# A change to a kernel

A Trainium2 kernel in raw Bass. Each change is traced through the code before it is run; then its result is given, and at the end why.

## The inputs

From the reference program:

~~~python
D_MODEL = 1024
BATCH = 1
SEQ = 512
DEPTH = 1
PLE_DIM = 256
SB_HEADS = 8
SB_HEAD_DIM = 64
SB_BLOCK = 128
RET_HEADS = 8
RET_QK_DIM = 64
RET_V_DIM = 128
RET_CHUNK = 128
ROPE_BASE = 10000.0
D_FF = 2816
CONV_WIDTH = 3
EPS = 1e-6
SB_W = SB_HEADS * SB_HEAD_DIM
RET_QK_W = RET_HEADS * RET_QK_DIM
RET_V_W = RET_HEADS * RET_V_DIM
IN_SPLITS = (SB_W, SB_W, SB_W, RET_QK_W, RET_QK_W, RET_V_W, RET_V_W, D_MODEL, D_MODEL)
D_IN = SB_W * 3 + RET_QK_W * 2 + RET_V_W * 2 + D_MODEL * 2
kernel_name = "hybrid_stickbreak_retention_convglu_ple"
_drawn_inputs = setup_inputs
def setup_inputs(seed: int = 0) -> dict:
    key = jax.random.key(seed)
    ks = jax.random.split(key, 20)
    def nrm(k, shape, fan_in):
        return jax.random.normal(k, shape, jnp.float32) * (fan_in ** -0.5)
    def gain(k, shape):
        return 1.0 + 0.1 * jax.random.normal(k, shape, jnp.float32)
    L = DEPTH
    return {
        "x": jax.random.normal(ks[0], (BATCH, SEQ, D_MODEL), jnp.float32),
        "p": jax.random.normal(ks[1], (DEPTH, BATCH, SEQ, PLE_DIM), jnp.float32),
        "g_mix": gain(ks[2], (L, D_MODEL)),
        "w_in": nrm(ks[3], (L, D_MODEL, D_IN), D_MODEL),
        "sb_q_gain": gain(ks[4], (L, SB_HEADS, SB_HEAD_DIM)),
        "sb_k_gain": gain(ks[5], (L, SB_HEADS, SB_HEAD_DIM)),
        "ret_norm_gain": gain(ks[6], (L, RET_HEADS, RET_V_DIM)),
        "w_branch_sb": nrm(ks[7], (L, SB_W, D_MODEL), SB_W),
        "w_branch_ret": nrm(ks[8], (L, RET_V_W, D_MODEL), RET_V_W),
        "w_out": nrm(ks[9], (L, D_MODEL, D_MODEL), D_MODEL),
        "g_ffn": gain(ks[10], (L, D_MODEL)),
        "w_up": nrm(ks[11], (L, D_MODEL, 2 * D_FF), D_MODEL),
        "conv_w": nrm(ks[12], (L, CONV_WIDTH, D_FF), CONV_WIDTH),
        "conv_b": 0.02 * jax.random.normal(ks[13], (L, D_FF), jnp.float32),
        "w_down": nrm(ks[14], (L, D_FF, D_MODEL), D_FF),
        "g_ple": gain(ks[15], (L, D_MODEL)),
        "w_ple_gate": nrm(ks[16], (L, D_MODEL, D_MODEL), D_MODEL),
        "w_ple_proj": nrm(ks[17], (L, PLE_DIM, D_MODEL), PLE_DIM),
    }
def setup_inputs(seed=0):
    import zlib
    import numpy as np
    out = dict(_drawn_inputs(seed))
    spreads = {}
    factors = {'sb_q_gain': 3.773, 'sb_k_gain': 3.613, 'conv_b': 6.035, 'g_ple': 3.797}
    for name, (base, spread) in spreads.items():
        noise = np.random.default_rng([zlib.crc32(name.encode()), seed]).standard_normal(out[name].shape)
        drawn = base * np.exp(spread * noise) if base else spread * noise
        out[name] = __import__('jax').numpy.asarray(drawn.astype(out[name].dtype))
    for name, factor in factors.items():
        out[name] = (out[name] * factor).astype(out[name].dtype)
    return out
~~~

## The kernel

This version passes the check below. Parts that the changes do not touch are left out, as marked.

~~~python
from contextlib import ExitStack
import concourse.bass as bass
from concourse import mybir
F32 = mybir.dt.float32
F32R = mybir.dt.float32r
I32 = mybir.dt.int32
ALU = mybir.AluOpType
ACT = mybir.ActivationFunctionType
P = 128
SEQ = 512
D = 1024
KD = D // P
NT = SEQ // P
PAIRS = 4
FB = 2816 // P
PB = 256 // P
EPS = 1e-6
RING = 3
# ... lines 19 to 26 left out
UP0 = OUT0 + KD
DOWN0 = UP0 + 2 * FB
DOWN_K = (8, 8, 6)
DOWN_ORDER = [mt for p in range(3) for mt in ((2 * p, 1), (2 * p + 1, 1), (2 * p, 2), (2 * p + 1, 2),
# ... lines 31 to 37 stand in the diff
T_H, T_YR, T_YS = 0, 8, 16
T_SBQ, T_SBK, T_SBV = 20, 21, 22
T_RQ, T_RK, T_RV = 23, 24, 25
# ... lines 41 to 56 left out
A_RS, A_ACC, A_CONV, A_C, A_SQR, A_U = 8, 9, 10, 12, 13, 16
A_P = 14
A_S = (12, 5, 13, 6)
A_SNAP = 7
# ... lines 61 to 77 stand in the diff
          conv_w, conv_b, consts, decay, rope, outT):
    with ExitStack() as ctx:
        def sb(name, shape, dt):
            return ctx.enter_context(nc.sbuf_tensor(name, shape, dt))
        def sem(name):
            return ctx.enter_context(nc.semaphore(name))
        hi = sb("hi", [P, N_TILES, SEQ], F32R)
        lo = sb("lo", [P, N_TILES, SEQ], F32R)
        fs = sb("fs", [P, N_F32, SEQ], F32)
        fs_flat = fs[:, :, :].rearrange("p t n -> p (t n)")
        w_f = [sb(f"w_f{r}", [P, 8, P], F32) for r in range(RING)]
        hi_ring = sb("w_hi", [P, RING, 8, P], F32R)
# ... lines 90 to 96 stand in the diff
        rfac = sb("rfac", [P, 1], F32)
        gain = sb("gain", [P, N_GAIN, 1], F32)
        cw = sb("cw", [P, 4, FB, 1], F32)
        eps = sb("eps", [P, 1], F32)
        eps_sq = sb("eps_sq", [P, 1], F32)
        bank = [ctx.enter_context(nc.psum_tensor(f"dense{b}", [P, SEQ], F32)) for b in range(3)]
        z = ctx.enter_context(nc.psum_tensor("z", [P, 2, SEQ], F32))
        aty = ctx.enter_context(nc.psum_tensor("aty", [P, 3, SEQ], F32))
        misc, ybank = aty[:, 0, :], aty[:, 2, :]
        bank += [aty[:, 1, :], aty[:, 2, :]]
        s_wdma = [sem(f"s_wdma{r}") for r in range(RING)]
        s_whi, s_wlo, s_used = sem("s_whi"), sem("s_wlo"), sem("s_used")
        s_cst, s_gmix, s_gain, s_eps, s_cr = sem("s_cst"), sem("s_gmix"), sem("s_gain"), sem("s_eps"), sem("s_cr")
# ... lines 110 to 133 left out
        s_gate, s_sig, s_madd, s_mhi, s_mlo = sem("s_gate"), sem("s_sig"), sem("s_madd"), sem("s_mhi"), sem("s_mlo")
        s_read = sem("s_read")
        s_hsum, s_tsum, s_thi, s_tlo = sem("s_hsum"), sem("s_tsum"), sem("s_thi"), sem("s_tlo")
# ... lines 137 to 143 stand in the diff
        s_rst, s_rln, s_rrs = sem("s_rst"), sem("s_rln"), sem("s_rrs")
        s_achi, s_aclo = sem("s_achi"), sem("s_aclo")
        s_w1hi, s_w1lo = sem("s_w1hi"), sem("s_w1lo")
        s_qdup, s_rdup, s_zero = sem("s_qdup"), sem("s_rdup"), sem("s_zero")
        s_fsq, s_fsqlo, s_xvar, s_fvar = sem("s_fsq"), sem("s_fsqlo"), sem("s_xvar"), sem("s_fvar")
        s_halo, s_c0, s_c1, s_c2, s_gelu = sem("s_halo"), sem("s_c0"), sem("s_c1"), sem("s_c2"), sem("s_gelu")
        s_ghi, s_glo = sem("s_ghi"), sem("s_glo")
# ... lines 151 to 165 left out
        def read(tile):
            return tile - (OUT0 - 17)
# ... lines 168 to 191 left out
        def at_row(t, hd, kb):
            first = 10 * hd + (5, 0, 3, 9)[kb]
# ... lines 194 to 220 left out
        def quarter(t, row, col):
            return t[:, 4 * row:4 * row + 4, col * HALF:(col + 1) * HALF]
# ... lines 223 to 225 left out
            return tiles.rearrange("p t (u n) -> p t u n", u=2)
        def form(t, n):
            return h_quarter(t, 0, 1) if n == 3 else in_rows(t[:, T_FORM[n]:T_FORM[n] + 2, :])
# ... lines 229 to 242 stand in the diff
            return DOWN_K[DOWN_ORDER[c - DOWN0][1]]
        def down_banks(p):
            return ((0, 1), (3, 4))[p % 2]
        def down_first(p):
            return DOWN0 + 6 * p + (4 if p < 3 else 3)
        def down_rows(row):
            return mrev[:, :] if row else fs[:, A_DT, :]
# ... lines 250 to 255 left out
        def region(n):
            return (z[:, 0, 0:HALF], z[:, 1, 0:HALF], aty[:, 0, 0:HALF], aty[:, 1, 0:HALF])[n - 1]
# ... lines 258 to 267 left out
        def _(sp):
            def load(c, r, src, kt, first=False):
                if not first:
                    sp.wait_ge(s_wlo, c - 2)
                sp.dma_start(w_f[r][:, 0:kt, :], src).then_inc(s_wdma[r], 16)
            def load_x(i):
                sp.dma_start(fs[:, A_X + 2 * i:A_X + 2 * i + 2, :], xT[:, 2 * i:2 * i + 2, :]).then_inc(s_x[i], 16)
            load(0, 0, w_in[0], 8, first=True)
# ... lines 276 to 282 stand in the diff
                for hd in range(2):
                    sp.dma_start(fs[64 * hd:64 * hd + 64, A_FAC, :],
                                 decay[j][0, hd, :].partition_broadcast(64)).then_inc(s_dec, 16)
            for c in range(3, 8):
                load(c, c % RING, w_in[c], 8)
                if c == 6:
                    sp.wait_ge(s_stat, 2)
                    load_fac(0)
            def swap_halves(j, t):
                sp.wait_ge(s_evac, EVACS * j + 4 + t)
                if isinstance(j, int) and j == 0:
                    sp.wait_ge(*((s_a, 3), (s_tr, 3))[t])
                elif t == 1:
                    sp.wait_ge(s_rot, 2 * j + 1)
# ... lines 297 to 300 left out
            def double(tile, done):
                for hd in range(2):
                    sp.dma_start(by_head(hd)[other(hd), tile, :].bitcast(F32), by_head(hd)[own(hd), tile, :].bitcast(F32)).then_inc(done, 16)
            def double_rq(j):
                sp.wait_ge(s_rhi, 2 * j + 1)
                double(T_RQ, s_rdup)
            def double_sbq(j):
                sp.wait_ge(s_nhi, 2 * j + 1)
# ... lines 309 to 357 left out
            for n, (m, t) in enumerate(DOWN_ORDER):
                k0 = sum(DOWN_K[:t])
# ... lines 360 to 366 left out
            def store(m):
                sp.wait_ge(s_y, m + 1)
                sp.dma_start(outT[m], fs[:, A_X + m, :]).then_inc(s_out, 16)
# ... lines 370 to 381 left out
            sp.wait_ge(s_y, KD)
            sp.dma_start(outT[KD - 2], fs[:, A_X + KD - 2, :]).then_inc(s_out, 16)
            for half in range(2):
                cols = slice(half * SEQ // 2, (half + 1) * SEQ // 2)
                sp.wait_ge(s_y, KD + 1 + half)
                sp.dma_start(outT[KD - 1][:, cols], fs[:, A_X + KD - 1, cols]).then_inc(s_out, 16)
            sp.wait_ge(s_out, 16 * (KD + 1))
        @block.gpsimd
        def _(pool):
# ... lines 391 to 394 left out
            pool.dma_start(cw[:, 0:3, :, 0], conv_w).then_inc(s_cw, 16)
            pool.dma_start(cw[:, 3, :, 0], conv_b).then_inc(s_cw, 16)
            pool.wait_ge(s_xrs, 1)
            pool.wait_ge(s_hd, H_DVE)
            for n in H_ORDER[H_DVE:]:
                if n == H_ORDER[H_DVE + 2]:
# ... lines 401 to 406 stand in the diff
            def split3(out, w1, w0, x1, x0, start, stop, skip=False):
                mm(out, w1, x1, start=start, stop=False, skip_group_check=skip)
                mm(out, w1, x0, start=False, stop=False, skip_group_check=skip)
                return mm(out, w0, x1, start=False, stop=stop, skip_group_check=skip)
            def chunk(c, r, b, kt, tile0, hooks=None, k_first=0, last=True, before=None, halved=False, used=1):
                if halved:
                    pe.wait_ge(s_w1lo, 1)
                else:
                    pe.wait_ge(s_wlo, c + 1)
                out = bank[b][:, :]
                for k in range(kt):
                    if before and k in before:
                        pe.wait_ge(*before[k])
                    ins = split3(out, w_hi[r][:, k, :], w_lo[r][:, k, :], hi[:, tile0 + k, :],
                                 lo[:, tile0 + k, :], start=(k_first + k == 0), stop=(last and k == kt - 1))
                    if k == kt - 1:
                        ins.then_inc(s_used, used)
                    if hooks and k in hooks:
                        hooks[k]()
            def stat(w, src, done):
                return mm(misc, cst[:, w, :], fs[:, src, :], start=True, stop=True).then_inc(done, 1)
# ... lines 428 to 451 left out
            def heads_scores(i, w, x, cols, first_col=0):
                for (wp, xp), first, last in (((hi, hi), True, False), ((hi, lo), False, False),
                                              ((lo, hi), False, True)):
                    for hd in range(2):
                        rows = slice(64 * hd, 64 * hd + 64)
# ... lines 457 to 542 left out
            def r_v(j, hooks, before):
                c = SLOTS * j + 7
                pe.wait_ge(s_wlo, c + 2)
                for step in range(2 * KD):
                    k, half = step // 2, step % 2
                    if before and half == 0:
                        pe.wait_ge(*before[k])
                    for i in (2 * half, 2 * half + 1):
                        rows = slice(i * P, (i + 1) * P)
# ... lines 552 to 568 left out
            def front(j, prev, first_chunk, tail=False):
                def at(f, *a):
                    return lambda: f(*a)
                places = {(0, 1): at(r_scores, prev, 0), (0, 6): at(r_scores, prev, 1), (1, 0): at(r_values, prev, 0),
# ... lines 573 to 579 left out
            def back(j, prev):
                def at(f, *a):
                    return lambda: f(*a)
                if prev is None:
                    places = {(3, 2): at(sb_scores, j, 0), (3, 4): at(turn_v, 0, 2, (s_misc, 2)),
# ... lines 585 to 587 left out
                    first, skip = 7, 2
                else:
                    places = {(3, 3): at(turn_v, j, 2, (s_misc, 3 * j + 1)), (3, 4): at(sb_scores, j, 0),
# ... lines 591 to 594 left out
                    first, skip = 8, 1
# ... lines 596 to 628 left out
            def moving_h(row, col):
                return lambda t, k: quarter(t, row, col)[:, k, :]
# ... lines 631 to 634 left out
            def product(out, r, k0, moving, start):
                for k in range(4):
                    ins = split3(out, w_hi[r][:, k0 + k, :], w_lo[r][:, k0 + k, :], moving(hi, k), moving(lo, k),
                                 start=(start and k == 0), stop=(k == 3), skip=True)
                ins.then_inc(s_prod, 1)
# ... lines 640 to 652 left out
            for m in range(2, KD - 1):
                i, c = m - 2, MERGE0 + 4 * (m - 1)
                r1, r2, r3 = c % RING, (c + 1) % RING, (c + 2) % RING
# ... lines 656 to 672 left out
                pe.wait_ge(s_form, 5 * i + 5)
# ... lines 674 to 676 left out
                pe.wait_ge(s_read, 2 * m - 1)
                branch_a(c + 2, r3, 1, used=3)
                pe.wait_ge(s_read, 2 * m)
# ... lines 680 to 682 left out
            pe.wait_ge(s_read, 13)
            branch_b(OUT0 - 1, 1, 1)
            def tile(t, b, c, r, kt, tile0, **kw):
                pe.wait_ge(s_read, read(t) - 3)
# ... lines 687 to 698 left out
            def up(u, b, **kw):
                tile(UP0 + u, b, UP0 + u, b, KD, T_H, **kw)
            up(0, UP0 % 3, before={k: (s_relo, k + 1) for k in range(KD)})
            up(1, (UP0 + 1) % 3, hooks={1: lambda: stat_res(1)})
            def moving_uform(n):
                return lambda t, k: t[:, T_UFORM[n] + k // 2, (k % 2) * HALF:(k % 2 + 1) * HALF]
# ... lines 705 to 735 stand in the diff
            def moving_gform(n):
                if n == 3:
                    return moving_g(0, 1)
                return lambda t, k: t[:, T_GFORM[n] + k // 2, (k % 2) * HALF:(k % 2 + 1) * HALF]
            def down_plain(c, b, **kw):
                t = DOWN_ORDER[c - DOWN0][1]
                chunk(c, c % RING, b, DOWN_K[t], T_G + sum(DOWN_K[:t]), k_first=(0 if t == 1 else DOWN_K[1]),
                      last=(t == 2), **kw)
            def down_products(p):
                i, c = DOWN_I + p, down_first(p)
                r1, r2, r3 = c % RING, (c + 1) % RING, (c + 2) % RING
                top, bottom = (bank[b] for b in down_banks(p))
                pe.wait_ge(s_form, 5 * i + 1)
# ... lines 749 to 753 left out
                pe.wait_ge(s_form, 5 * i + 2)
                pe.wait_ge(s_gtlo, 4)
                product(region(2), r2, 0, moving_gform(1), True)
                pe.wait_ge(s_form, 5 * i + 3)
# ... lines 758 to 760 left out
                pe.wait_ge(s_form, 5 * i + 4)
# ... lines 762 to 765 left out
                pe.wait_ge(s_form, 5 * i + 5)
                pe.wait_ge(s_dcopy, 4 * p + 3)
                product(region(1), r2, 0, moving_gform(3), False)
            def down_pair(p):
                c, (top, bottom) = DOWN0 + 6 * p, down_banks(p)
                pe.wait_ge(s_read, read(DOWN0) - 3 if p < 2 else read(DOWN0 + 2 * p - 4))
# ... lines 772 to 805 left out
        def _(act):
# ... lines 807 to 818 left out
            def raw_square(p):
                if p == 3:
                    act.wait_ge(s_xacc, 1)
                rows = x_squares(p)
# ... lines 823 to 955 left out
            def sb_high(j, g):
                act.wait_ge(s_tr, 3 * j + g + 1)
                first = 0
# ... lines 959 to 1074 left out
            def raw_gate(n):
                act.wait_ge(s_used, GATE0 + n + 1)
                nc.scalar.copy(fs[:, A_SG[n // 2] + n % 2, :], bank[n % 3][:, :]).then_inc(s_gate, 1)
# ... lines 1078 to 1099 left out
            def high_form(n, done):
                act.wait_ge(s_tsum, done)
                nc.scalar.copy(form(hi, n), form_raw(n)).then_inc(s_thi, 1)
# ... lines 1103 to 1108 left out
                run(g, g, ACT.Sigmoid, s_sig)
            high(MERGE0 // 3, 1)
            def high_merged(m, ring):
# ... lines 1112 to 1118 stand in the diff
                act.wait_ge(s_wdma[r], 16 * (c // RING + 1))
                act.wait_ge(s_used, c - 1)
                nc.scalar.copy(w_hi[r][:, 4:8, :], w_f[r][:, 4:8, :]).then_inc(s_whi, 1)
            def high_behind(c, product, kt):
                act.wait_ge(s_wdma[c % RING], 16 * (c // RING + 1))
                act.wait_ge(s_prod, product)
                nc.scalar.copy(w_hi[c % RING][:, 0:kt, :], w_f[c % RING][:, 0:kt, :]).then_inc(s_whi, 1)
            def first_forms(i, c):
                act.wait_ge(s_used, c - 1)
                high_weight_form(i, 1, 1, (c + 1) % RING, 0)
                high_last_quarter(c + 1)
            def plain_gate(t):
                act.wait_ge(s_used, MERGE0 + t + 1)
# ... lines 1132 to 1142 left out
            for m in range(2, KD - 1):
                i, c = m - 2, MERGE0 + 4 * (m - 1)
                r1, r2, r3 = c % RING, (c + 1) % RING, (c + 2) % RING
                act.wait_ge(s_used, c)
                high_weight_form(i, 2, 3, r3, 4)
                act.wait_ge(s_prod, 7 * i + 1)
# ... lines 1149 to 1152 left out
                nc.scalar.copy(p1_copy(), region(1)).then_inc(s_snap, 1)
# ... lines 1154 to 1201 left out
            def conv(f):
                act.wait_ge(s_read, read(UP0 + 2 * f))
                run(fs[:, A_C, :], fs_flat[:, A_CONV * SEQ + 2:A_CONV * SEQ + 2 + SEQ], ACT.Identity, s_c0,
                    scale=cw[:, 2, f, :], bias=cw[:, 3, f, :])
            def gelu(f):
                act.wait_ge(s_c2, f + 1)
                run(fs[:, A_C, :], fs[:, A_C, :], ACT.Gelu_apprx_tanh, s_gelu)
            def high_g(f):
                act.wait_ge(s_read, read(UP0 + 2 * f + 1))
                nc.scalar.copy(hi[:, T_G + f, :], fs[:, A_U, :]).then_inc(s_ghi, 1)
# ... lines 1212 to 1230 left out
            def up_ahead(c):
                high(c // RING, c % RING)
            def up_step(f, forms=None, behind=None):
                c = UP0 + 2 * f
                high_g(f - 1)
                up_ahead(c + 3)
                if forms:
                    forms()
                conv(f)
                if behind:
                    behind()
# ... lines 1242 to 1275 stand in the diff
            def first_wholes():
                act.wait_ge(s_aclo, 1)
                whole_h(9, 0, 0, 1)
            def second_wholes():
                act.wait_ge(s_utlo, 1)
                whole_h(14, 1, 0, 0)
                act.wait_ge(s_utlo, 2)
# ... lines 1283 to 1289 left out
            up_step(2, second_wholes)
            high_uform(4, 0, 14, 5)
            high_uform(3, 1, 13, 6)
            high_uform(2, 1, 17, 7)
# ... lines 1294 to 1301 stand in the diff
                act.wait_ge(s_gsum, 8 * part + 3)
                nc.scalar.copy(hi[:, T_GFORM[1] + part, :], fs[:, a, :]).then_inc(s_gthi, 1)
                act.wait_ge(s_gsum, 8 * part + 5)
                nc.scalar.copy(g_part(hi, 0, 1, part), two_halves(b)).then_inc(s_gthi, 1)
                up_step(19 + 2 * part)
# ... lines 1307 to 1314 left out
            act.wait_ge(s_used, DOWN0)
            for n, at in ((2, 0), (4, 2)):
                for part in range(2):
                    act.wait_ge(s_gsum, 8 * part + (6 if n == 2 else 8))
                    nc.scalar.copy(hi[:, T_GFORM[n] + part, :], fs[:, A_GF[part][at], :]).then_inc(s_gthi, 1)
            def down_weights(p):
                i, c = DOWN_I + p, down_first(p)
                r1, r2, r3 = c % RING, (c + 1) % RING, (c + 2) % RING
                high(c // RING, r1)
                first_forms(i, c)
                act.wait_ge(s_used, c)
                high_weight_form(i, 2, 3, r3, 0)
                if p:
                    act.wait_ge(s_read, read(DOWN0 + 2 * p - 1))
                act.wait_ge(s_prod, 7 * i + 1)
                nc.scalar.copy(down_half(0, 0), region(1)).then_inc(s_dcopy, 1)
                high_weight_form(i, 4, 4, r1, 0)
                act.wait_ge(s_prod, 7 * i + 3)
                nc.scalar.copy(down_half(1, 1), region(2)).then_inc(s_dcopy, 1)
                high_weight_form(i, 3, 2, r2, 0)
                act.wait_ge(s_prod, 7 * i + 4)
                nc.scalar.copy(down_half(0, 1), region(1)).then_inc(s_dcopy, 1)
# ... lines 1337 to 1382 left out
        def _(dve):
            def tt(out, a, b, op, done):
                return nc.vector.tensor_tensor(out, a, b, op).then_inc(done, 1)
            def stt(out, a, scalar, b, op0, op1, done):
                return nc.vector.scalar_tensor_tensor(out=out, in0=a, scalar=scalar, in1=b, op0=op0,
                                                      op1=op1).then_inc(done, 1)
# ... lines 1389 to 1399 left out
            def raw_sum(n):
# ... lines 1401 to 1403 left out
                if n < 3:
                    dve.wait_ge(s_xsq, n + 2)
                    rows = x_squares(n + 1)
# ... lines 1407 to 1576 left out
            def sb_low(j, g):
                dve.wait_ge(s_athi, 3 * j + g + 1)
                first = 0
# ... lines 1580 to 1586 left out
            def y_add(j):
                dve.wait_ge(s_ysmove, 32 * (j + 1))
                for hd in range(2):
                    rows = slice(64 * hd, 64 * hd + 64)
# ... lines 1591 to 1736 left out
            def low_first_weights(c):
                r = c % RING
                dve.wait_ge(s_whi, c + 1)
                tt(w_lo[r][:, :, :], w_f[r][:, :, :], w_hi[r][:, :, :], ALU.subtract, s_form)
            def weight_sums(i, c):
                r1, r2 = c % RING, (c + 1) % RING
                a11, a12 = w_f[r1][:, 0:4, :], w_f[r1][:, 4:8, :]
                a21, a22 = w_f[r2][:, 0:4, :], w_f[r2][:, 4:8, :]
                dve.wait_ge(s_wdma[r2], 16 * ((c + 1) // RING + 1))
                if i:
# ... lines 1747 to 1755 stand in the diff
                tt(w_lo[r][:, k0:k0 + 4, :], weight_form(n, i), w_hi[r][:, k0:k0 + 4, :], ALU.subtract, s_form)
            def low_last_quarter(c):
                r = c % RING
                dve.wait_ge(s_whi, c + 1)
                nc.vector.tensor_tensor(w_lo[r][:, 4:8, :], w_f[r][:, 4:8, :], w_hi[r][:, 4:8, :],
                                        ALU.subtract).then_inc(s_wlo, 2)
# ... lines 1762 to 1766 left out
            def branch(m, t, used, b, ring):
                g = fs[:, A_SG[ring] + t, :]
                dve.wait_ge(s_used, used)
                tt(g, bank[b][:, :], g, ALU.mult, s_read)
            def merge(m, ring):
                g0, g1 = fs[:, A_SG[ring], :], fs[:, A_SG[ring] + 1, :]
                dve.wait_ge(s_read, 2 * m + 2)
# ... lines 1774 to 1798 left out
            for m in range(2, KD - 1):
                i, c = m - 2, MERGE0 + 4 * (m - 1)
                r1, r2, r3 = c % RING, (c + 1) % RING, (c + 2) % RING
# ... lines 1802 to 1872 left out
            a_pad = fs_flat[:, A_CONV * SEQ:A_CONV * SEQ + SEQ + 2]
            cv, rs = fs[:, A_C, :], fs[:, A_RS, :]
            def gate_path(f, b):
                dve.wait_ge(s_used, UP0 + 2 * f + 1)
                tt(a_pad[:, 2:], bank[b][:, :], rs, ALU.mult, s_read)
            def convolve(f):
                dve.wait_ge(s_c0, f + 1)
                stt(cv, a_pad[:, 1:SEQ + 1], cw[:, 1, f, :], cv, ALU.mult, ALU.add, s_c1)
                dve.wait_ge(s_c1, f + 1)
                stt(cv, a_pad[:, 0:SEQ], cw[:, 0, f, :], cv, ALU.mult, ALU.add, s_c2)
            def gated(f, b):
                dve.wait_ge(s_used, UP0 + 2 * f + 2)
                dve.wait_ge(s_gelu, f + 1)
                tt(fs[:, A_U, :], bank[b][:, :], cv, ALU.mult, s_read)
            def low_g(f):
                u = fs[:, A_U, :]
                dve.wait_ge(s_ghi, f + 1)
                tt(lo[:, T_G + f, :], u, hi[:, T_G + f, :], ALU.subtract, s_glo)
            residual(7, 0, G_FFN, OUT0 + 8, (OUT0 + 7) % 3)
            low((UP0 + 2) // 3, (UP0 + 2) % 3)
            low_acc(1)
            nc.vector.memset(a_pad[:, 0:2], 0.0).then_inc(s_halo, 1)
            dve.wait_ge(s_halo, 1)
            low((UP0 + 3) // 3, (UP0 + 3) % 3)
# ... lines 1897 to 1935 stand in the diff
                c = UP0 + 2 * f
                up_ahead(c + 2)
                value(f - 1)
                if between:
                    between()
                low_g(f - 1)
                up_ahead(c + 3)
                gate_path(f, c % 3)
# ... lines 1944 to 1977 stand in the diff
                if done:
                    dve.wait_ge(s_usum, done)
                tt(fs[:, row, :], fs[:, x, :], fs[:, y, :], ALU.subtract, s_usum)
            def low_uform(n, part, row, done):
                dve.wait_ge(s_uthi, done)
                tt(lo[:, T_UFORM[n] + part, :], fs[:, row, :], hi[:, T_UFORM[n] + part, :], ALU.subtract, s_utlo)
# ... lines 1984 to 2001 left out
            up_step(1, first_forms_of_h, lambda: h_form(9, 13, 9, 5, 0))
            up_step(2, second_lows, third_lows)
            h_form(14, 14, 15, 6, 0)
            h_form(13, 17, 13, 7, 0)
            h_form(17, 17, 9, 0, 6)
            up_step(3, fourth_lows, lambda: h_form(9, 9, 17, 8, 0))
# ... lines 2008 to 2015 stand in the diff
                def first_wholes():
                    dve.wait_ge(s_glo, UP_BLOCKS[-1])
# ... lines 2018 to 2049 left out
            dve.wait_ge(s_glo, FB)
# ... lines 2051 to 2103 left out
            def down_weights(p):
                i, c = DOWN_I + p, down_first(p)
                r1, r2, r3 = c % RING, (c + 1) % RING, (c + 2) % RING
# ... lines 2107 to 2181 left out
def _constants(np):
    i = np.arange(P)
    consts = np.zeros((P, N_CONST, P), np.float32)
# ... lines 2185 to 2195 left out
    half = i % 32
# ... lines 2197 to 2201 left out
def kernel(**inputs):
# ... lines 2203 to 2214 left out
    consts, decay, rope = _constants(np)
# ... lines 2216 to 2231 left out
    for name, value in laid.items():
        value = np.ascontiguousarray(value)
# ... lines 2234 to 2239 left out
~~~

## The check

Each version is built for the chip and then run in the instruction-level simulator with its race detector on. The run must end, and the outputs must be finite and agree with the reference within bounds. A version can fail by a data race, a semaphore race, a deadlock, NaN or inf, wrong values, a read of memory that it has not written, or a refusal by the build. The simulator fills memory that was never written with NaN and refuses most reads of bytes that still belong to an earlier tile. The race detector takes semaphore waits and drains, with what follows from them, as order. Queue order serves between TensorE's matmuls and transposes, except in the row-tile case below; on another engine it does not order a compute instruction's write after an earlier compute instruction's read, whatever the distance. It also counts as data races, when nothing orders them, two engines on one PSUM bank and 32-partition quadrant, reads included; two matmuls from different row tiles of one tiling mode into one bank and quadrant; and two Pool instructions in which different Q7 cores both read or both write the same 16 partitions, the cores being counted from each operand's start partition. A wait on an engine's compute instruction covers its earlier compute instructions. Most reads of SBUF or PSUM bytes last written under another tensor's name are refused, padding included.

## Change 1, to the kernel above

~~~diff
--- before.py
+++ after.py
@@ -31,7 +31,7 @@
                                               (2 * p, 0), (2 * p + 1, 0))]
 DOWN_ORDER += [(6, 1), (7, 1), (6, 2), (6, 0), (7, 0), (7, 2)]
 GATE_PAIRS = 5
-UP_BLOCKS = (5, 7, 9, 11, 13, 15, 17)
+UP_BLOCKS = (5, 6, 8, 9, 11, 12, 14, 15, 17)
 DOWN_I = GATE_PAIRS + len(UP_BLOCKS)
 PLE0 = DOWN0 + 3 * KD
 PLET0 = DOWN0 + KD
@@ -61,17 +61,18 @@
 HALF = SEQ // 2
 T_FORM = {1: 30, 2: 28, 4: 26}
 A_SD = (10, 11, 12, 16)
-A_SU = (13, 14, 15, 9)
+A_SU = ((13, 18), 14, 15, 9)
 A_USNAP = 17
 T_UFORM = {1: 24, 2: 28, 3: 26, 4: 30}
 A_GF = ((14, 17, 15), (9, 17, 13))
 T_GFORM = {1: 30, 2: 4, 4: 6}
 A_DT = 17
-N_F32 = 18
+N_F32 = 19
 H_DVE = 4
 H_ORDER = (0, 1, 2, 4, 3, 5, 6, 7)
 C_ONES, C_BLOCK, C_IDENT, C_NEGU, C_NEG1, C_MASK = range(6)
 N_CONST = 6
+N_LOADED = C_NEGU + 1
 G_MIX, G_FFN, G_PLE, G_RET, G_SBQ, G_SBK = 0, 8, 16, 24, 32, 36
 N_GAIN = 40
 def build(nc, xT, pT, w_in, w_a, w_b, w_out, w_up, w_down, w_pg, w_pp, g_mix, g_ffn, g_ple, g_ret, g_sbq, g_sbk,
@@ -90,7 +91,7 @@
         lo_ring = sb("w_lo", [P, RING, 8, P], F32R)
         w_hi = [hi_ring[:, r, :, :] for r in range(RING)]
         w_lo = [lo_ring[:, r, :, :] for r in range(RING)]
-        cst = sb("cst", [P, N_CONST, P], F32)
+        cst = sb("cst", [P, N_LOADED, P], F32)
         ones_r = sb("ones_r", [P, P], F32R)
         mrev = sb("mrev", [P, SEQ], F32)
         block_r = sb("block_r", [P, P], F32R)
@@ -137,7 +138,9 @@
         s_ssum, s_shi, s_form = sem("s_ssum"), sem("s_shi"), sem("s_form")
         s_usum, s_uthi, s_utlo = sem("s_usum"), sem("s_uthi"), sem("s_utlo")
         s_uwhole = sem("s_uwhole")
-        s_usnap, s_ucomb = sem("s_usnap"), sem("s_ucomb")
+        s_usnap = sem("s_usnap")
+        s_half11, s_half12, s_half22, s_half21 = sem("s_half11"), sem("s_half12"), sem("s_half22"), sem("s_half21")
+        s_upsum, s_sumdma = sem("s_upsum"), sem("s_sumdma")
         s_gsum, s_gthi, s_gtlo, s_dx = sem("s_gsum"), sem("s_gthi"), sem("s_gtlo"), sem("s_dx")
         s_prod, s_snap, s_comb = sem("s_prod"), sem("s_snap"), sem("s_comb")
         s_xt, s_rsq, s_rehi, s_relo, s_acc = sem("s_xt"), sem("s_rsq"), sem("s_rehi"), sem("s_relo"), sem("s_acc")
@@ -229,14 +232,22 @@
         def form_raw(n):
             return in_rows({1: fs[:, 2:5:2, :], 2: fs[:, 12:14, :], 3: fs[:, 0:2, :], 4: fs[:, 16:18, :]}[n])
         def weight_form(n, i):
-            return fs[:, (A_S if i < GATE_PAIRS else A_SU if i < DOWN_I else A_SD)[n - 1], :].rearrange("p (k n) -> p k n", k=4)
+            rows = A_S if i < GATE_PAIRS else A_SU if i < DOWN_I else A_SD
+            row = rows[n - 1][(i - GATE_PAIRS) % 2] if rows is A_SU and n == 1 else rows[n - 1]
+            return fs[:, row, :].rearrange("p (k n) -> p k n", k=4)
+        def sums_before(i):
+            return 4 * (i if i < GATE_PAIRS else i - len(UP_BLOCKS))
         def g_part(t, row, col, part):
             k0 = T_G + 4 * row + 2 * part
             return t[:, k0:k0 + 2, col * HALF:(col + 1) * HALF]
-        def up_next(n):
-            return UP_BLOCKS[n + 1] - 1 if n + 1 < len(UP_BLOCKS) else FB - 4
-        def up_copy(half):
-            return fs[:, A_USNAP, half * HALF:(half + 1) * HALF]
+        def second_of_two(n):
+            return UP_BLOCKS[n] - 1 in UP_BLOCKS
+        def up_region(n, name):
+            places = {"x": (z[:, 0, :], aty[:, 1, :]), "y": (z[:, 1, :], aty[:, 2, :]), "z": (aty[:, 0, :], bank[2])}
+            return places[name][1 if second_of_two(n) else 0][:, 0:HALF]
+        def up_copy(k):
+            row = fs[:, A_USNAP, :] if k < 2 else mrev[:, :]
+            return row[:, (k % 2) * HALF:(k % 2 + 1) * HALF]
         def two_halves(row):
             return fs[:, row, :].rearrange("p (u n) -> p u n", u=2)
         def down_k(c):
@@ -276,7 +287,7 @@
             for i in range(4):
                 load_x(i)
             load(1, 1, w_in[1], 8, first=True)
-            sp.dma_start(cst[:, :, :], consts).then_inc(s_cst, 16)
+            sp.dma_start(cst[:, :, :], consts[:, 0:N_LOADED, :]).then_inc(s_cst, 16)
             load(2, 2, w_in[2], 8, first=True)
             sp.dma_start(fs[:, A_COS:A_COS + 2, :], rope[:, :, :]).then_inc(s_rope, 16)
             def load_fac(j):
@@ -401,6 +412,19 @@
                     pool.wait_ge(s_f, 2)
                 x = fs[:, A_X + n, :]
                 nc.gpsimd.tensor_tensor(x, x, fs[:, A_RS, :], ALU.mult).then_inc(s_hf, 1)
+            def first_sum(n):
+                i, u = GATE_PAIRS + n, 2 * UP_BLOCKS[n] + 1
+                row = weight_form(1, i)
+                pool.wait_ge(s_used, UP0 + u - 6)
+                if n < 2:
+                    pool.wait_ge(s_utlo, 6)
+                else:
+                    pool.wait_ge(s_form, 5 * (i - 1))
+                pool.dma_start(row, w_up[u, :, 0:4, :]).then_inc(s_sumdma, 16)
+                pool.wait_ge(s_sumdma, 32 * n + 16)
+                pool.dma_start(row, w_up[u, :, 4:8, :], accum_op=ALU.add).then_inc(s_sumdma, 16)
+            for n in range(len(UP_BLOCKS)):
+                first_sum(n)
         @block.tensor
         def _(pe):
             mm = nc.tensor.matmul
@@ -705,31 +729,42 @@
             def up_block(n):
                 i, c = GATE_PAIRS + n, UP0 + 2 * UP_BLOCKS[n]
                 r1, r2, r3 = c % RING, (c + 1) % RING, (c + 2) % RING
+                first, second, corner = up_region(n, "x"), up_region(n, "y"), up_region(n, "z")
                 pe.wait_ge(s_form, 5 * i + 1)
-                product(region(1), r1, 0, moving_h(0, 0), True)
-                pe.wait_ge(s_form, 5 * i + 2)
+                if n >= 2:
+                    pe.wait_ge(s_read, read(UP0 + 2 * UP_BLOCKS[n - 2] + 1))
+                else:
+                    pe.wait_ge(s_read, read(UP0 + 2 * UP_BLOCKS[0] - 3))
+                product(first, r1, 0, moving_h(0, 0), True)
+                product(corner, r1, 4, moving_h(1, 0), True)
+                pe.wait_ge(s_form, 5 * i + (2 if second_of_two(n) else 3))
                 pe.wait_ge(s_utlo, 8)
-                product(region(2), r2, 0, moving_uform(1), True)
-                pe.wait_ge(s_usnap, 2 * n + 1)
-                product(region(1), r1, 4, moving_h(1, 0), False)
+                pe.wait_ge(s_usnap, 4 * n + 1)
+                product(first, r3, 0, moving_uform(2), False)
                 pe.wait_ge(s_form, 5 * i + 3)
-                product(region(3), r3, 0, moving_uform(2), True)
+                product(second, r2, 0, moving_uform(1), True)
                 pe.wait_ge(s_form, 5 * i + 4)
-                pe.wait_ge(s_usnap, 2 * n + 2)
-                product(region(2), r1, 0, moving_h(1, 1), False)
+                pe.wait_ge(s_usnap, 4 * n + 2)
+                product(first, r1, 0, moving_uform(3), False)
+                pe.wait_ge(s_form, 5 * i + 5)
+                pe.wait_ge(s_usnap, 4 * n + 3)
+                product(second, r1, 4, moving_h(1, 1), False)
                 pe.wait_ge(s_wlo, c + 2)
-                product(region(4), r2, 4, moving_uform(4), True)
-                pe.wait_ge(s_form, 5 * i + 5)
-                pe.wait_ge(s_ucomb, 6 * n + 1)
-                product(region(3), r2, 0, moving_uform(3), False)
-            for f in range(1, UP_BLOCKS[-1] + 1):
+                pe.wait_ge(s_usnap, 4 * n + 4)
+                product(first, r2, 4, moving_uform(4), False)
+            def up_between(f):
+                pe.wait_ge(s_read, read(UP0 + 2 * f - 5))
+                chunk(UP0 + 2 * f, (UP0 + 2 * f) % 3, (UP0 + 2 * f) % 3, KD, T_H, used=5 if f - 2 in UP_BLOCKS else 3)
+                chunk(UP0 + 2 * f + 1, (UP0 + 2 * f + 1) % 3, (UP0 + 2 * f + 1) % 3, KD, T_H)
+            for f in range(1, UP_BLOCKS[-1] + 2):
                 if f in UP_BLOCKS:
                     up_block(UP_BLOCKS.index(f))
-                else:
-                    up(2 * f, (UP0 + 2 * f) % 3, used=3 if f - 1 in UP_BLOCKS else 1)
+                elif f - 1 in UP_BLOCKS:
+                    up_between(f)
+                else:
+                    up(2 * f, (UP0 + 2 * f) % 3)
                     up(2 * f + 1, (UP0 + 2 * f + 1) % 3)
-            up(2 * UP_BLOCKS[-1] + 2, (UP0 + 2 * UP_BLOCKS[-1] + 2) % 3, used=3)
-            for u in range(2 * UP_BLOCKS[-1] + 3, 2 * FB):
+            for u in range(2 * UP_BLOCKS[-1] + 4, 2 * FB):
                 up(u, (UP0 + u) % 3)
             def moving_g(row, col):
                 return lambda t, k: t[:, T_G + 4 * row + k, col * HALF:(col + 1) * HALF]
@@ -1112,7 +1147,7 @@
                 act.wait_ge(s_madd, m + 1)
                 nc.scalar.copy(hi[:, T_M + m, :], fs[:, A_SG[ring], :]).then_inc(s_mhi, 1)
             def high_weight_form(i, n, count, r, k0):
-                act.wait_ge(s_ssum, 4 * i + count)
+                act.wait_ge(s_ssum, sums_before(i) + count)
                 nc.scalar.copy(w_hi[r][:, k0:k0 + 4, :], weight_form(n, i)).then_inc(s_shi, 1)
             def high_last_quarter(c):
                 r = c % RING
@@ -1242,34 +1277,80 @@
                 if f < FB - 1:
                     up_ahead(c + 4)
                 gelu(f)
-            def up_entry(n):
+            def high_up_form(n, form, slot):
+                i, c = GATE_PAIRS + n, UP0 + 2 * UP_BLOCKS[n]
+                r, k0 = (c + slot[0]) % RING, slot[1]
+                if form == 1:
+                    act.wait_ge(s_sumdma, 32 * (n + 1))
+                else:
+                    act.wait_ge(s_upsum, 3 * n + form - 1)
+                nc.scalar.copy(w_hi[r][:, k0:k0 + 4, :], weight_form(form, i)).then_inc(s_shi, 1)
+            def up_snap(n, k, region, product):
+                act.wait_ge(s_prod, 7 * (GATE_PAIRS + n) + product)
+                nc.scalar.copy(up_copy(k), up_region(n, region)).then_inc(s_usnap, 1)
+            def high_quarter_behind(c, product):
+                r = c % RING
+                act.wait_ge(s_wdma[r], 16 * (c // RING + 1))
+                act.wait_ge(s_prod, product)
+                nc.scalar.copy(w_hi[r][:, 4:8, :], w_f[r][:, 4:8, :]).then_inc(s_whi, 1)
+            def up_tile_ahead(n):
                 f, c = UP_BLOCKS[n] - 1, UP0 + 2 * UP_BLOCKS[n]
-                i, r1, r2, r3 = GATE_PAIRS + n, c % RING, (c + 1) % RING, (c + 2) % RING
+                high_last_quarter(c + 1)
                 high_g(f - 1)
-                first_forms(i, c)
+                high_up_form(n, 1, (1, 0))
+                conv(f)
                 act.wait_ge(s_used, c)
-                high_weight_form(i, 2, 3, r3, 0)
-                act.wait_ge(s_prod, 7 * i + 1)
-                nc.scalar.copy(up_copy(0), region(1)).then_inc(s_usnap, 1)
-                high_weight_form(i, 4, 4, r1, 0)
+                high_up_form(n, 2, (2, 0))
+            def up_first(n):
+                f, i, c = UP_BLOCKS[n], GATE_PAIRS + n, UP0 + 2 * UP_BLOCKS[n]
+                if n:
+                    act.wait_ge(s_half11, n)
+                up_snap(n, 0, "x", 1)
+                high_up_form(n, 3, (0, 0))
+                gelu(f - 1)
                 act.wait_ge(s_prod, 7 * i + 2)
-                nc.scalar.copy(up_copy(1), region(2)).then_inc(s_usnap, 1)
-                high_weight_form(i, 3, 2, r2, 0)
+                high_up_form(n, 4, (0, 4))
+                if n + 1 < len(UP_BLOCKS):
+                    high_g(f - 1)
+                if n:
+                    act.wait_ge(s_half12, n)
+                up_snap(n, 1, "x", 3)
+                high_behind(c + 2, 7 * i + 3, 8)
+                if n:
+                    act.wait_ge(s_half22, n)
+                up_snap(n, 2, "y", 4)
+            def up_second(n):
+                f, i, c = UP_BLOCKS[n], GATE_PAIRS + n, UP0 + 2 * UP_BLOCKS[n]
+                high_up_form(n, 2, (2, 0))
+                up_snap(n - 1, 3, "x", 5)
+                high_up_form(n, 1, (1, 0))
+                high_quarter_behind(c + 1, 7 * i - 1)
+                act.wait_ge(s_half11, n)
+                up_snap(n, 0, "x", 1)
+                high_up_form(n, 3, (0, 0))
+                conv(f - 1)
+                act.wait_ge(s_prod, 7 * i + 2)
+                high_up_form(n, 4, (0, 4))
+                act.wait_ge(s_half12, n)
+                up_snap(n, 1, "x", 3)
+                high_behind(c + 2, 7 * i + 3, 8)
+                act.wait_ge(s_half22, n)
+                up_snap(n, 2, "y", 4)
+                gelu(f - 1)
+                up_snap(n, 3, "x", 5)
+                high_g(f - 1)
+                high_behind(c + 3, 7 * i + 6, 8)
+                high_behind(c + 4, 7 * i + 7, 8)
                 conv(f)
-            def up_block(n):
-                i, f, c = GATE_PAIRS + n, UP_BLOCKS[n], UP0 + 2 * UP_BLOCKS[n]
-                high_behind(c + 2, 7 * i + 4, 8)
-                gelu(f - 1)
-                high_behind(c + 3, 7 * i + 5, 8)
+                gelu(f)
+            def up_last(n):
+                f, i, c = UP_BLOCKS[n], GATE_PAIRS + n, UP0 + 2 * UP_BLOCKS[n]
                 high_g(f - 1)
+                up_snap(n, 3, "x", 5)
+                high_behind(c + 3, 7 * i + 6, 8)
                 conv(f)
                 high_behind(c + 4, 7 * i + 7, 8)
                 gelu(f)
-            def up_round(n):
-                up_entry(n)
-                up_block(n)
-                for f in range(UP_BLOCKS[n] + 1, up_next(n)):
-                    up_step(f)
             def high_uform(n, part, row, done):
                 act.wait_ge(s_usum, done)
                 nc.scalar.copy(hi[:, T_UFORM[n] + part, :], fs[:, row, :]).then_inc(s_uthi, 1)
@@ -1294,8 +1375,13 @@
             act.wait_ge(s_utlo, 4)
             whole_h(9, 1, 0, 1)
             up_step(3, None, lambda: high_uform(4, 1, 9, 8))
-            for n in range(len(UP_BLOCKS)):
-                up_round(n)
+            for n in range(0, len(UP_BLOCKS) - 1, 2):
+                up_tile_ahead(n)
+                up_first(n)
+                up_second(n + 1)
+            up_tile_ahead(len(UP_BLOCKS) - 1)
+            up_first(len(UP_BLOCKS) - 1)
+            up_last(len(UP_BLOCKS) - 1)
             for part in range(2):
                 a, b, _ = A_GF[part]
                 up_step(18 + 2 * part)
@@ -1747,9 +1833,9 @@
                     dve.wait_ge(s_form, 5 * i)
                 tt(weight_form(1, i), a21, a22, ALU.add, s_ssum)
                 tt(weight_form(3, i), a11, a21, ALU.subtract, s_ssum)
-                dve.wait_ge(s_ssum, 4 * i + 1)
+                dve.wait_ge(s_ssum, sums_before(i) + 1)
                 tt(weight_form(2, i), weight_form(1, i), a11, ALU.subtract, s_ssum)
-                dve.wait_ge(s_ssum, 4 * i + 3)
+                dve.wait_ge(s_ssum, sums_before(i) + 3)
                 tt(weight_form(4, i), a12, weight_form(2, i), ALU.subtract, s_ssum)
             def low_weight_form(i, n, count, r, k0):
                 dve.wait_ge(s_shi, 4 * i + count)
@@ -1897,39 +1983,43 @@
             dve.wait_ge(s_rrs, 1)
             gate_path(0, UP0 % 3)
             convolve(0)
-            def second_sum(n):
-                i = GATE_PAIRS + n
-                dve.wait_ge(s_prod, 7 * i + 4)
-                dve.wait_ge(s_usnap, 2 * n + 1)
+            def tap(f, t):
+                if t == 1:
+                    dve.wait_ge(s_c0, f + 1)
+                    stt(cv, a_pad[:, 1:SEQ + 1], cw[:, 1, f, :], cv, ALU.mult, ALU.add, s_c1)
+                else:
+                    dve.wait_ge(s_c1, f + 1)
+                    stt(cv, a_pad[:, 0:SEQ], cw[:, 0, f, :], cv, ALU.mult, ALU.add, s_c2)
+            def up_left(n):
+                dve.wait_ge(s_prod, 7 * (GATE_PAIRS + n) + 2)
+                dve.wait_ge(s_usnap, 4 * n + 1)
                 dve.wait_ge(s_c2, UP_BLOCKS[n])
-                tt(a_pad[:, 2 + HALF:], region(3), up_copy(0), ALU.add, s_ucomb)
-            def gate_block(n):
-                i = GATE_PAIRS + n
-                dve.wait_ge(s_prod, 7 * i + 3)
-                tt(a_pad[:, 2:2 + HALF], region(1), rs[:, 0:HALF], ALU.mult, s_ucomb)
-                dve.wait_ge(s_prod, 7 * i + 5)
-                dve.wait_ge(s_ucomb, 6 * n + 1)
-                tt(a_pad[:, 2 + HALF:], region(2), a_pad[:, 2 + HALF:], ALU.add, s_ucomb)
-                dve.wait_ge(s_ucomb, 6 * n + 3)
-                tt(a_pad[:, 2 + HALF:], a_pad[:, 2 + HALF:], rs[:, HALF:SEQ], ALU.mult, s_read)
-            def value_block(n):
-                i, f = GATE_PAIRS + n, UP_BLOCKS[n]
+                tt(a_pad[:, 2:2 + HALF], up_region(n, "z"), up_copy(0), ALU.add, s_half11)
+            def up_right(n):
+                dve.wait_ge(s_prod, 7 * (GATE_PAIRS + n) + 6)
+                dve.wait_ge(s_usnap, 4 * n + 2)
+                tt(a_pad[:, 2 + HALF:], up_region(n, "y"), up_copy(1), ALU.add, s_half12)
+            def up_scaled(n):
+                dve.wait_ge(s_half11, n + 1)
+                dve.wait_ge(s_half12, n + 1)
+                tt(a_pad[:, 2:], a_pad[:, 2:], rs, ALU.mult, s_read)
+            def up_values(n):
+                dve.wait_ge(s_usnap, 4 * n + 4)
+                dve.wait_ge(s_glo, UP_BLOCKS[n])
+                tt(fs[:, A_U, HALF:SEQ], up_copy(3), up_copy(2), ALU.add, s_half22)
+            def up_gated(n):
                 u = fs[:, A_U, :]
-                dve.wait_ge(s_prod, 7 * i + 7)
-                tt(u[:, 0:HALF], region(3), up_copy(0), ALU.add, s_ucomb)
-                dve.wait_ge(s_usnap, 2 * n + 2)
-                dve.wait_ge(s_ucomb, 6 * n + 4)
-                tt(u[:, HALF:SEQ], u[:, 0:HALF], up_copy(1), ALU.add, s_ucomb)
-                dve.wait_ge(s_ucomb, 6 * n + 5)
-                tt(u[:, 0:HALF], region(4), u[:, 0:HALF], ALU.add, s_ucomb)
-                dve.wait_ge(s_ucomb, 6 * n + 6)
-                dve.wait_ge(s_gelu, f + 1)
-                tt(u, u, cv, ALU.mult, s_read)
+                dve.wait_ge(s_prod, 7 * (GATE_PAIRS + n) + 7)
+                dve.wait_ge(s_gelu, UP_BLOCKS[n] + 1)
+                tt(u[:, 0:HALF], up_region(n, "x"), cv[:, 0:HALF], ALU.mult, s_half21)
+                dve.wait_ge(s_half22, n + 1)
+                dve.wait_ge(s_half21, n + 1)
+                tt(u[:, HALF:SEQ], u[:, HALF:SEQ], cv[:, HALF:SEQ], ALU.mult, s_read)
             def up_ahead(c):
                 low(c // RING, c % RING)
             def value(f):
                 if f in UP_BLOCKS:
-                    value_block(UP_BLOCKS.index(f))
+                    up_gated(UP_BLOCKS.index(f))
                 else:
                     gated(f, (UP0 + 1 + 2 * f) % 3)
             def up_step(f, between=None, behind=None):
@@ -1944,34 +2034,81 @@
                 if behind:
                     behind()
                 convolve(f)
-            def up_entry(n):
+            def up_sum(n, form):
+                i, c = GATE_PAIRS + n, UP0 + 2 * UP_BLOCKS[n]
+                r1, r2 = c % RING, (c + 1) % RING
+                dve.wait_ge(s_wdma[r1], 16 * (c // RING + 1))
+                if form == 2:
+                    dve.wait_ge(s_sumdma, 32 * (n + 1))
+                    tt(weight_form(2, i), weight_form(1, i), w_f[r1][:, 0:4, :], ALU.subtract, s_upsum)
+                elif form == 3:
+                    dve.wait_ge(s_wdma[r2], 16 * ((c + 1) // RING + 1))
+                    tt(weight_form(3, i), w_f[r1][:, 0:4, :], w_f[r2][:, 0:4, :], ALU.subtract, s_upsum)
+                else:
+                    dve.wait_ge(s_upsum, 3 * n + 1)
+                    tt(weight_form(4, i), w_f[r1][:, 4:8, :], weight_form(2, i), ALU.subtract, s_upsum)
+            def low_up_form(n, form, slot):
+                i, c = GATE_PAIRS + n, UP0 + 2 * UP_BLOCKS[n]
+                count = form if form > 2 or not second_of_two(n) else 3 - form
+                low_weight_form(i, form, count, (c + slot[0]) % RING, slot[1])
+            def up_lead(n):
                 f, c = UP_BLOCKS[n] - 1, UP0 + 2 * UP_BLOCKS[n]
-                i, r1, r2, r3 = GATE_PAIRS + n, c % RING, (c + 1) % RING, (c + 2) % RING
+                up_sum(n, 3)
+                value(f - 1)
+                up_sum(n, 4)
                 low_first_weights(c)
+                low_g(f - 1)
+                low_last_quarter(c + 1)
+                low_up_form(n, 1, (1, 0))
+            def up_first(n):
+                f = UP_BLOCKS[n] - 1
+                gate_path(f, (UP0 + 2 * f) % 3)
+                tap(f, 1)
+                low_up_form(n, 2, (2, 0))
+                tap(f, 0)
+                low_up_form(n, 3, (0, 0))
+                value(f)
+                low_up_form(n, 4, (0, 4))
+            def up_second(n):
+                f, c = UP_BLOCKS[n], UP0 + 2 * UP_BLOCKS[n]
+                up_sum(n, 2)
+                up_sum(n, 3)
+                up_sum(n, 4)
+                low_first_weights(c)
+                low_g(f - 2)
+                low_up_form(n, 2, (2, 0))
+                low_last_quarter(c + 1)
+                low_up_form(n, 1, (1, 0))
+                up_left(n - 1)
+                up_right(n - 1)
+                up_scaled(n - 1)
+                up_values(n - 1)
+                low_up_form(n, 3, (0, 0))
+                tap(f - 1, 1)
+                low_up_form(n, 4, (0, 4))
+                tap(f - 1, 0)
+                up_left(n)
+                up_ahead(c + 2)
                 value(f - 1)
-                weight_sums(i, c)
+                up_sum(n + 1, 2)
                 low_g(f - 1)
-                low_weight_form(i, 1, 1, r2, 0)
-                low_last_quarter(c + 1)
-                low_weight_form(i, 2, 2, r3, 0)
-                low_weight_form(i, 4, 3, r1, 0)
-                gate_path(f, (c - 2) % 3)
-                low_weight_form(i, 3, 4, r2, 0)
-                convolve(f)
-            def up_block(n):
+                up_right(n)
+                up_scaled(n)
+                up_ahead(c + 3)
+                tap(f, 1)
+                tap(f, 0)
+                up_values(n)
+            def up_last(n):
                 f, c = UP_BLOCKS[n], UP0 + 2 * UP_BLOCKS[n]
-                value(f - 1)
-                second_sum(n)
+                low_g(f - 1)
+                up_left(n)
                 up_ahead(c + 2)
-                gate_block(n)
-                low_g(f - 1)
+                up_right(n)
+                up_scaled(n)
+                up_values(n)
                 up_ahead(c + 3)
-                convolve(f)
-            def up_round(n):
-                up_entry(n)
-                up_block(n)
-                for f in range(UP_BLOCKS[n] + 1, up_next(n)):
-                    up_step(f)
+                tap(f, 1)
+                tap(f, 0)
             def h_form(row, x, y, wholes, done):
                 if wholes:
                     dve.wait_ge(s_uwhole, wholes)
@@ -2008,8 +2145,14 @@
             low_uform(2, 1, 17, 7)
             low_uform(4, 1, 9, 8)
             dve.wait_ge(s_utlo, 8)
-            for n in range(len(UP_BLOCKS)):
-                up_round(n)
+            up_sum(0, 2)
+            for n in range(0, len(UP_BLOCKS) - 1, 2):
+                up_lead(n)
+                up_first(n)
+                up_second(n + 1)
+            up_lead(len(UP_BLOCKS) - 1)
+            up_first(len(UP_BLOCKS) - 1)
+            up_last(len(UP_BLOCKS) - 1)
             for part in range(2):
                 a, b, e = A_GF[part]
                 base = 8 * part
~~~

### Trace

1. Hunks in order.
- `UP_BLOCKS` becomes nine blocks, (5,6) (8,9) (11,12) (14,15) and 17, so `DOWN_I` is 14.
- `A_SU` gives form 1 two rows, 13 and 18. `N_F32` is 19. `N_LOADED` is 4, and `cst` shrinks.
- Semaphores: `s_ucomb` goes; `s_half11/12/22/21`, `s_upsum` and `s_sumdma` come.
- Helpers: `weight_form`, `sums_before`, `second_of_two`, `up_region` (x, y, z in z/aty or aty/bank[2]), `up_copy` (row 17 and `mrev`).
- The `consts` DMA is cut to four planes.
- Pool gets `first_sum`: a plain DMA and an accumulating DMA into the form 1 row.
- PE gets a new `up_block`, `up_between` and loop.
- ACT gets new per-block functions. `high_weight_form` counts by `sums_before`.
- DVE: `weight_sums` counts likewise. The up blocks get `up_sum`, `up_lead`, `up_first`, `up_second`, `up_last` and the half combinations. The up path no longer calls `weight_sums`.

2. Space. `T_FORM[1]` is 30 with two tiles, which suggests `N_TILES` = 32; its line is left out. Under that value hi+lo is 131072, fs 38912, the w rings 36864, cst 2048, ones_r 512, mrev 2048, block_r 512, and the small tensors about 608 when padded. The sum is 212576. see below Uses of `C_NEG1` or `C_MASK` through `cst` would lie in lines left out.

3. Ring and bank numbers. `r_v` waits `c + 2` at `SLOTS * j + 7`, consistent with SLOTS = 9. `high(MERGE0 // 3, 1)` serves chunk `MERGE0 + 1`, which gives MERGE0 % 3 = 0. That fits MERGE0 42, OUT0 68, UP0 76 and DOWN0 120. Block 0 has c=86, r1=2, r2=0, r3=1. Block 1 has c=88, r1=1, r2=2, r3=0.

4. Algebra. Products 1, 3, 5, 7 accumulate in x, with snapshots after 1, 3 and 5. Product 2 is in z; 4 and 6 are in y, with a snapshot after 4. C11 = z+copy0, C12 = y+copy1, C22 = copy3+copy2, C21 = x. These are the sums the old `region` code formed. Each `start=False` follows the opening of the same bank, and no other group opens there meanwhile.

5. Is `bank[2]` free for block 1's corner? Tile u=7 uses (76+7)%3 = 2 and is read by `value(3)` in DVE's `up_lead(0)`. Block 1's product waits `s_form` 31, from the later `low_first_weights(88)`, and that covers the read. Tiles 14, 20 and 26 land in bank 0 and tiles 15, 21 and 27 in bank 1, so none uses bank 2 before blocks 3, 5 and 7. Afterwards block 3's corner waits `s_form` 41, from `low_first_weights(94)`, which DVE issues after `up_left(1)`. Closed.

6. `s_used`. After u=9 it is UP0+10. Tile u=14 adds 5 to give UP0+15, and after block 17 tile u=36 adds 3. Pool's `first_sum(2)` waits UP0+11, which u=14 supplies; u=14 needs `s_wlo` UP0+15, from `up_ahead(c + 2)`, ahead of DVE's `up_sum(2, 2)`. No cycle appears.

7. Deadlock inside the first pair. ACT `up_first(0)`: snap 0 needs product 1, form 3 needs `s_upsum` 2, and `gelu(4)` needs `s_c2` 5 from DVE `tap(4, 0)`, which stands after low form 2. That form was copied in `up_tile_ahead`. Form 4 needs product 2, and snap 1 needs product 3, hence `s_form` 28 (low form 2). Snap 2 needs product 4. Block 1's form 2 goes to ring 0, k 0:4, last read by product 4, which snap 2 has waited for. Form 1 goes to ring 2, k 0:4, read by product 5, which snap 3 has waited for. These run on.

8. Pool DMAs. The accumulate waits `32 * n + 16` for the plain copy before it reads the row, as the Trainium skill's DMA page requires of an accumulate after another DMA to the same bytes. An accumulating DMA from GpSimd is legal there. Row 13 was last an h form: `s_utlo` 6 covers its low reader `low_uform(3, 1, 13, 6)`. For n ≥ 2, `s_form` 5(i-1) covers block n-2, the last owner of that row. Closed for form 1.

9. Rows 14, 15 and 9 (forms 2, 3, 4) are still single. The removed block held `dve.wait_ge(s_form, 5 * i)` before its sums. What orders DVE's new writes after the reads of the previous block's low forms? DVE's own queue order does not serve for a write after a read.
- Row 14: low form 2 of block 0 precedes `tap(4, 0)`, which feeds `s_c2` 5, then `gelu(4)`, then `value(4)`'s wait `s_gelu` 5. This covers `up_sum(1, 2)`.
- Row 9: `up_sum(1, 4)` waits `s_upsum` 4, DVE's own `up_sum(1, 2)`, issued after low form 4. Covered.
- Row 15: `low_up_form(0, 3, (0, 0))` reads row 15 after `tap(4, 0)`, and `up_sum(1, 3)` writes it: `tt(weight_form(3, i), w_f[r1]..., w_f[r2]..., ALU.subtract, s_upsum)`.

10. Every DVE wait between that read and that write:
- `value(4)`: `s_used` UP0+10 is chunk u=9, issued long before; `s_gelu` 5 follows `s_c2` 5, so it covers only up to `tap(4, 0)`, which precedes the read.
- low form 4: `s_shi` 24. ACT had waited `s_upsum` 3, `s_c2` 5 and `s_prod` 37. Product 37 is block 0's second and needs of `s_form` only 26. The read signals `s_form` 29.
- `up_sum(1, 2)`: `s_wdma[1]` for chunk 88, whose `load` waits `s_wlo` 86; `s_sumdma` 64, whose Pool side waits `s_used` UP0+7 and `s_utlo` 6.
- `up_sum(1, 3)`: `s_wdma[2]` for chunk 89, whose `load` waits `s_wlo` 87, reached by `low_last_quarter(87)` in `up_lead(0)`, earlier than the read.
None follows `s_form` 29. The wait on `s_upsum` 4 comes only in `up_sum(1, 4)`, after the write. Some `sp` lines are left out, but the printed `load` asks nothing later.

11. Do the other blocks cover row 15? `up_sum(2, 3)` follows `s_sumdma` 96, behind u=14 and `s_wlo` 91, so it is covered. For `up_sum(3, 3)`, `s_sumdma` 128 carries only `s_form` 35, while block 2's low form 3 signals 39. The hole repeats in blocks 3, 5 and 7.

12. Remaining: `up_left` waits `s_c2` before rewriting `a_pad`, `up_values` waits `s_glo` before `A_U`, and the snapshots wait `s_half11/12/22` before reusing `up_copy`. These close. Earlier uses of `mrev` are in lines left out.

13. Weighing. No deadlock or wrong algebra was found, and space appears to fit. The fault is DVE's write of row 15 in `up_sum(1, 3)`, which no wait orders after the read of row 15 by block 0's low form 3. It stands in the program on every schedule. The forecast is a data race report in the second block of the first pair.

Verdict before the run: it fails with a data race (chance of passing: 24 in 100).

### Result

The version failed with a semaphore race.

~~~text
SemaphoreRace: DVE (I-7918) waits for semaphore $204 s_sumdma >= 32, which can be met by Pool (I-641) (incremented it to 16), Pool (I-643) (incremented it to 32) and also by Pool (I-641) (incremented it to 16), Pool (I-646) (incremented it to 48): on hardware the wait may pass after either.
~~~

## Trying a fix

The message: `s_sumdma` >= 32 (DVE I-7918) can be met by Pool I-641 with I-643, or I-641 with I-646. These fit `up_sum(0, 2)`, block 0's plain and accumulating DMAs, and block 1's plain DMA. `first_sum(1)` waits only for `s_used` UP0+7 and `s_utlo` 6 before its plain DMA, so some engines' increments of I-646 may land before I-643's last ones. The two-DMA `first_sum` loop set it off. A repair must order each block's plain DMA after the previous accumulate; waiting for 32 * n there serves the DVE, ACT and Pool waits of every block. A second missing wait, found by steps 9 to 11, is mended too: `up_sum(1, 3)` rewrites row 15 unordered after low form 3. Waiting for `s_upsum` 3 * n + 1 orders it, since form 2's sum is issued after that read.

~~~diff
--- before.py
+++ after.py
@@ -421,4 +421,6 @@
                 else:
                     pool.wait_ge(s_form, 5 * (i - 1))
+                if n:
+                    pool.wait_ge(s_sumdma, 32 * n)
                 pool.dma_start(row, w_up[u, :, 0:4, :]).then_inc(s_sumdma, 16)
                 pool.wait_ge(s_sumdma, 32 * n + 16)
@@ -2044,4 +2046,5 @@
                 elif form == 3:
                     dve.wait_ge(s_wdma[r2], 16 * ((c + 1) // RING + 1))
+                    dve.wait_ge(s_upsum, 3 * n + 1)
                     tt(weight_form(3, i), w_f[r1][:, 0:4, :], w_f[r2][:, 0:4, :], ALU.subtract, s_upsum)
                 else:
~~~

Block 1's first increment now follows both of block 0's, so 32 has one meaning, and so on for each block. The Pool wait depends only on DMAs already issued, and the DVE wait only on form 2's sum, always issued before form 3's; neither can deadlock. No space is added. What remains is a fault in lines left out, such as an earlier use of `mrev` or a constant plane no longer loaded. A pass is likely. Chance of passing: 77 in 100.

The patched version passed the check.

The pass confirms that one `s_sumdma` serves once block n's plain DMA waits for `32 * n`; the patched version was not run on a chip. The patch cures the fault and gives up any overlap of one block's accumulate with the next block's plain DMA. The try's word "must" was too strict: a semaphore per row of form 1, with counts of its own, was another place to mend, since the wait on `s_form` already orders a row's next plain DMA after the waits for that row's earlier block. The row 15 wait was not run alone, so no run shows that it was needed.

## Why change 1 failed

The Trainium skill's DMA page gives the deciding rule: one semaphore per in-flight slot, because a later DMA's engine completions can fill an earlier one's count. DMAs that share a semaphore are safe when each later increment is ordered after the increments that the wait counted, or after the wait itself. Block 1's plain DMA was ordered neither after block 0's accumulate nor after DVE's wait for 32, so a chip is exposed to wrong weights too (not run).

Before the change, the form 1 sums of the up blocks came from DVE's own `weight_sums`, counted on `s_ssum` by that one engine. No DMA completion entered the count.

The trace in hindsight. Step 8 went wrong. It checked `pool.wait_ge(s_sumdma, 32 * n + 16)` inside one trip and closed form 1, never asking which increments could make up the full count once the next trip had issued. Step 10 even wrote down what block 1's Pool side waits for; set beside the missing wait for block 0's accumulate, that shows the race.

The row 15 fault of steps 9 to 11 is a separate matter. The printed waits leave that write unordered after the read, but the message does not report it, and the patched version mends it in the same run, so the runs do not settle it. Step 13 ranked it as the fault of the change, so the verdict named a data race where the check reported a semaphore race.

To carry over. When a loop issues DMAs that all raise one semaphore, list for every wait each DMA that may already be in flight, the next trip's included; if the wait's count can be reached without every increment of the DMA it stands for, the wait does not show that this DMA has landed.
